# A change to a kernel

A Trainium2 kernel in raw Bass. Each change is traced through the code before it is run; then its result is given, and at the end why.

## The inputs

From the reference program:

~~~python
D_MODEL = 1024
BATCH = 1
SEQ = 512
DEPTH = 2
N_META = 16
EXPAND = 2
D_INNER = EXPAND * D_MODEL
N_A = DEPTH // 2
N_B = DEPTH - N_A
GLA_HEADS = 4
GLA_DK_TOTAL = D_INNER // 2
GLA_HEAD_K = GLA_DK_TOTAL // GLA_HEADS
GLA_HEAD_V = D_INNER // GLA_HEADS
GLA_GATE_RANK = 16
GLA_GATE_NORMALIZER = 16.0
GLA_CHUNK = 16
GLA_IN_COLS = 2 * GLA_DK_TOTAL + D_INNER + GLA_GATE_RANK + D_INNER
FOX_HEADS = 16
FOX_HEAD_DIM = D_INNER // FOX_HEADS
FOX_BLOCK = 128
FOX_IN_COLS = 2 * D_INNER
KV_COLS = 2 * D_INNER + FOX_HEADS
RMS_EPS = 1e-6
NEG_INF = -1e30
kernel_name = "gla_fox_yoco_meta_hybrid"
_drawn_inputs = setup_inputs
def setup_inputs(seed: int = 0) -> dict:
    key = jax.random.key(seed)
    ks = jax.random.split(key, 16)
    f32 = jnp.float32
    nrm = lambda k, shape, scale: jax.random.normal(k, shape, f32) * scale
    return {
        "x": nrm(ks[0], (BATCH, SEQ, D_MODEL), 1.0),
        "meta_tokens": nrm(ks[1], (N_META, D_MODEL), 1.0),
        "norm_g": 1.0 + nrm(ks[2], (DEPTH, D_MODEL), 0.02),
        "gla_w_in": nrm(ks[3], (N_A, D_MODEL, GLA_IN_COLS), D_MODEL ** -0.5),
        "gla_w_gate_up": nrm(ks[4], (N_A, GLA_GATE_RANK, GLA_DK_TOTAL), GLA_GATE_RANK ** -0.5),
        "gla_b_gate": nrm(ks[5], (N_A, GLA_DK_TOTAL), 0.02),
        "gla_head_norm_g": 1.0 + nrm(ks[6], (N_A, GLA_HEAD_V), 0.02),
        "gla_w_out": nrm(ks[7], (N_A, D_INNER, D_MODEL), 0.5 * D_INNER ** -0.5),
        "kv_norm_g": 1.0 + nrm(ks[8], (D_MODEL,), 0.02),
        "fox_w_kv": nrm(ks[9], (D_MODEL, KV_COLS), D_MODEL ** -0.5),
        "fox_b_forget": nrm(ks[10], (FOX_HEADS,), 0.02),
        "fox_w_in": nrm(ks[11], (N_B, D_MODEL, FOX_IN_COLS), D_MODEL ** -0.5),
        "fox_w_out": nrm(ks[12], (N_B, D_INNER, D_MODEL), 0.5 * D_INNER ** -0.5),
        "final_norm_g": 1.0 + nrm(ks[13], (D_MODEL,), 0.02),
    }
def setup_inputs(seed=0):
    import zlib
    import numpy as np
    out = dict(_drawn_inputs(seed))
    spreads = {}
    factors = {'norm_g': 4.274,
     'gla_b_gate': 8.0,
     'gla_head_norm_g': 8.0,
     'kv_norm_g': 8.0,
     'fox_b_forget': 8.0,
     'final_norm_g': 2.746}
    for name, (base, spread) in spreads.items():
        noise = np.random.default_rng([zlib.crc32(name.encode()), seed]).standard_normal(out[name].shape)
        drawn = base * np.exp(spread * noise) if base else spread * noise
        out[name] = __import__('jax').numpy.asarray(drawn.astype(out[name].dtype))
    for name, factor in factors.items():
        out[name] = (out[name] * factor).astype(out[name].dtype)
    return out
~~~

## The kernel

This version passes the check below. Parts that the changes do not touch are left out, as marked.

~~~python
import concourse.bass as bass
from concourse import mybir
from contextlib import ExitStack
F32 = mybir.dt.float32
F32R = mybir.dt.float32r
I32 = mybir.dt.int32
ALU = mybir.AluOpType
ACT = mybir.ActivationFunctionType
AX = mybir.AxisListType
P = 128
D_MODEL = 1024
D_INNER = 2 * D_MODEL
# ... lines 13 to 15 left out
HALF = T // 2
KT = D_MODEL // P
# ... lines 18 to 20 left out
CH = 1024
GLA_HEADS = 4
GLA_DK, GLA_DV = D_INNER // 2 // GLA_HEADS, D_INNER // GLA_HEADS
CT, VT = GLA_DK // P, GLA_DV // P
# ... lines 25 to 29 left out
YT = D_INNER // P
EPS = 1e-6
LO_RING, HI_RING = 6, 4
# ... lines 33 to 62 left out
S0, NS = 2, 15
# ... lines 64 to 68 left out
FIRST_STRIPS = ["Q00", "Q01", "K00", "K01", "V00", "R00", "V01", "R01", "V02", "R02", "V03", "R03"]
GP = [(x, h) for h in range(1, GLA_HEADS) for x in "qkvrws"]
GP_STRIPS = {"q": ("Q", 0, 1), "k": ("K", 0, 1), "v": ("V", 1, 0), "r": ("R", 1, 0), "w": ("V", 3, 2), "s": ("R", 3, 2)}
GP_BANK = {1: 2, 6: 2, 7: 2, 2: 3, 5: 0, 3: 0, 4: 1}
GP_ORDER = []
for _n in range(len(GP)):
    GP_ORDER += [(1, _n)] + ([(3, _n - 1)] if _n else []) + [(p, _n) for p in (2, 6, 5, 7, 4)]
GP_ORDER += [(3, len(GP) - 1)]
GP_AT = {x: i + 1 for i, x in enumerate(GP_ORDER)}
T_AT = {0: 1, 2: 2, 1: 3, 3: 4}
GP_OUT, GP_OUT_W = ("11", "22", "21", "12"), ("22", "21", "11", "12")
def pair(x, h):
    return GP.index((x, h))
# ... lines 82 to 88 stand in the diff
                "V02", "G10", "G11", "R02", "X01", "A00", "V03", "A01", "X02", "R03", "A02", "X03"]
    first = [f"A{h - 1}3", f"X{h}0"]
    gates = [f"G{h + 1}{t}" for t in range(CT)] if h + 1 < GLA_HEADS else []
    return (first + gates + [f"X{h}1", f"A{h}0", f"A{h}1", f"X{h}2", f"A{h}2", f"X{h}3"]
            + ([f"A{h}3"] if h + 1 == GLA_HEADS else []))
def strassen(h):
    return S0 <= h < NS
# ... lines 96 to 131 left out
    elif _job[0] in "XG" or _job in ("K00", "LOWF"):
# ... lines 133 to 149 left out
CHUNKS = (FIRST_STRIPS + [c for n in range(len(GP)) for c in pair_chunks(n)] + [f"W{d}{half}" for d in range(KT) for half in "ab"]
# ... lines 151 to 153 left out
CHUNK = {c: n for n, c in enumerate(CHUNKS)}
def loaded(c):
    return c[0] != "e" and not (c[0] == "s" and c[2] in "456") and not (c[0] == "p" and c[3] == "e")
LOADED = [c for c in CHUNKS if loaded(c)]
AT = {c: n for n, c in enumerate(LOADED)}
LOADS = [sum(loaded(CHUNKS[m]) for m in range(n % LO_RING, n + 1, LO_RING)) for n in range(len(CHUNKS))]
# ... lines 160 to 177 left out
def program(nc, xT, consts, vecs, w_low, w_up, w_all, w_f, out, rows_out):
    with ExitStack() as c:
        def sb(name, shape, dt=F32, on=c):
            return on.enter_context(nc.sbuf_tensor(name, shape, dt))
        def sem(name):
            return c.enter_context(nc.semaphore(name))
# ... lines 184 to 195 left out
        with ExitStack() as one:
            y = sb("y", [P, YT, T], F32, one)
            raw = sb("raw", [P, LO_RING, CH], F32, one)
        y_lo = sb("y_lo", [P, YT, T], F32R)
        w_lo = sb("w_lo", [P, LO_RING, CH], F32R)
        w_hi = sb("w_hi", [P, HI_RING, CH], F32R)
# ... lines 202 to 206 left out
        with ExitStack() as one:
            rstd = sb("rstd", [P, T], F32, one)
        rstd_lo = sb("rstd_lo", [P, T], F32R)
# ... lines 210 to 213 left out
        th = sb("th", [P, 3, KT // 2, HALF], F32R)
# ... lines 215 to 218 left out
        with ExitStack() as one:
# ... lines 220 to 227 left out
            s2 = sb("s2", [P, CT, T], F32, one)
# ... lines 229 to 280 left out
                    s1_hi = sb("s1_hi", [P, CH // 2], F32R, three)
# ... lines 282 to 299 left out
        GP_X = {1: (part_of(xh, 0, 0), part_of(xl, 0, 0)), 2: (part_of(xh, 1, 0), part_of(xl, 1, 0)), 3: (part_of(xh, 1, 1), part_of(xl, 1, 1)),
                5: (th[:, 0], part_of(tl, 0, 0)), 6: (th[:, 1], part_of(tl, 0, 1)), 7: (th[:, 2], part_of(tl, 1, 0)),
                4: (part_of(xh, 0, 1), part_of(tl, 1, 1))}
        def four(ap):
            return ap.rearrange("p (k n) -> p k n", n=P)
# ... lines 305 to 313 stand in the diff
        def pair_to(n):
            x, h = GP[n]
# ... lines 316 to 371 left out
        h_loaded = [sem(f"h_loaded{k}") for k in range(KT)]
        w_loaded = [sem(f"w_loaded{n}") for n in range(LO_RING)]
        ones_loaded = sem("ones_loaded")
        first_loaded, set_hi, half_lo = (sem(n) for n in ("first_loaded", "set_hi", "half_lo"))
        vec_loaded, low_loaded, cst_loaded, up_loaded, f_loaded, stored = (
            sem(n) for n in ("vec_loaded", "low_loaded", "cst_loaded", "up_loaded", "f_loaded", "stored"))
        hi_made, lo_made = sem("hi_made"), sem("lo_made")
        job_done, half_done, sums_done, score_done, rtok_done, prob_done = (
            sem(n) for n in ("job_done", "half_done", "sums_done", "score_done", "rtok_done", "prob_done"))
        xh_made, xl_made, squared, added, rooted, rstd_made, rtok_made = (
            sem(n) for n in ("xh_made", "xl_made", "squared", "added", "rooted", "rstd_made", "rtok_made"))
        low_made, zeroed, stack_zeroed, g_stack_zeroed, glow_copied, glow_summed, glow_hi, glow_lo, up_lo, up_stacked = (
# ... lines 384 to 390 stand in the diff
        masked, ghi_made, glo_made, hsq_made, hacc_made, y_made, yn_made, yhi_made, ylo_made = (
            sem(n) for n in ("masked", "ghi_made", "glo_made", "hsq_made", "hacc_made", "y_made", "yn_made", "yhi_made", "ylo_made"))
        h_made, zh_made, zl_made, x2g_made, x2_normed, x2h_made, x2l_made = (
            sem(n) for n in ("h_made", "zh_made", "zl_made", "x2g_made", "x2_normed", "x2h_made", "x2l_made"))
        t_made, thi_made, tlo_made, sum_made, s1hi_made, s1lo_made, prod_done = (
            sem(n) for n in ("t_made", "thi_made", "tlo_made", "sum_made", "s1hi_made", "s1lo_made", "prod_done"))
        copied, out_made, y_kept, y_back = (sem(n) for n in ("copied", "out_made", "y_kept", "y_back"))
        sq_made, acc_made = sem("sq_made"), sem("acc_made")
        sum_hi, sum_lo = sem("sum_hi"), sem("sum_lo")
        norm_spread, diag_made = sem("norm_spread"), sem("diag_made")
        tail_summed, tail_rooted, tail_root, tail_diag, tail_spread, tail_turned, row_act, row_dve, stored_act = (
            sem(n) for n in ("tail_summed", "tail_rooted", "tail_root", "tail_diag", "tail_spread", "tail_turned", "row_act", "row_dve", "stored_act"))
        f_copied, f_sum, f_logit, f_act, cum_done, cum_made, sums_kept, sub_made, pads = (
            sem(n) for n in ("f_copied", "f_sum", "f_logit", "f_act", "cum_done",
                             "cum_made", "sums_kept", "sub_made", "pads"))
        sub_loaded = [sem(f"sub_loaded{b}") for b in range(NBLK)]
        kf_made, khi_made, klo_made, qhi_made, qlo_made, biased = (
            sem(n) for n in ("kf_made", "khi_made", "klo_made", "qhi_made", "qlo_made", "biased"))
# ... lines 409 to 458 left out
        def wait_chunk_used(eng, n):
            name = CHUNKS[n]
            if name[0] == "p":
                eng.wait_ge(prod_done, GP_AT[({"a": 2, "e": 3, "b": 4}[name[3]], int(name[1:3]))])
            elif name[0] == "u":
                g, part = int(name[1]), int(name[2])
                if part < VH - 1:
                    eng.wait_ge(u_used, (VH - 1) * g + part + 1)
                else:
                    eng.wait_ge(job_done, JOB[f"u{g}"] + 1)
            elif name[0] in "rqe" and strassen(int(name[1:])):
                eng.wait_ge(prod_done, made(int(name[1:]), {"r": 2, "e": 3, "q": 4}[name[0]]))
            elif name[0] == "s":
                eng.wait_ge(prod_done, tail_made(int(name[1]), ("n1", "n", "m1", "m", "5", "6", "3")[int(name[2])]))
            elif name[0] not in "Ww":
                eng.wait_ge(job_done, JOB[name] + 1)
            elif name[2] == "b":
                eng.wait_ge(job_done, JOB[name[0:2]] + 1)
            else:
                eng.wait_ge(half_done, int(name[1]) + 1 if name[0] == "W" else KT + 1 + min(int(name[1]), 3))
# ... lines 479 to 482 left out
        def _(sp):
            def load(n):
                if n >= LO_RING:
                    wait_chunk_used(sp, n - LO_RING)
                sp.dma_start(raw[:, n % LO_RING, :], w_all[AT[CHUNKS[n]]]).then_inc(w_loaded[n % LO_RING], 16)
            for k in range(KT):
                sp.dma_start(hT[:, k, :], xT[:, k, :]).then_inc(h_loaded[k], 16)
                if k == 0:
                    sp.dma_start(raw[:, 0, 0:CH // 2], w_all[0, :, 0:CH // 2]).then_inc(first_loaded, 16)
                if k == 2:
                    sp.dma_start(raw[:, 0, CH // 2:CH], w_all[0, :, CH // 2:CH]).then_inc(w_loaded[0], 16)
            load(1)
            sp.dma_start(ones, consts[:, C_ONES:C_ALL]).then_inc(ones_loaded, 16)
            load(2)
            sp.dma_start(cst[:, 0:C_ONES], consts[:, 0:C_ONES]).then_inc(cst_loaded, 16)
            load(3)
# ... lines 499 to 501 left out
            for r in (R_HI, R_MID):
# ... lines 503 to 522 stand in the diff
                else:
                    sp.wait_ge(g_cum, CT * GLA_HEADS + 1)
# ... lines 525 to 536 left out
            for n in range(4, len(CHUNKS)):
                if n in spread:
                    spread_sums(spread[n])
                if n == CHUNK["W2b"]:
                    sp.wait_ge(prod_done, len(GP_ORDER))
# ... lines 542 to 555 left out
                if n == back:
                    sp.wait_ge(prod_done, made(NS - 1, PRODUCTS[-1]))
# ... lines 558 to 560 left out
                if n == CHUNK[f"r{FOX_HEADS - 1}"] + LO_RING:
                    done(sp, f"r{FOX_HEADS - 1}")
                    sp.wait_ge(zhi_made, YT // 2 + 1)
# ... lines 564 to 570 stand in the diff
                sp.wait_ge(final_made, d // 2 + 1)
# ... lines 572 to 578 left out
        def _(pool):
            nc.gpsimd.memset(y_lo[0:R_ALL, 12:15, :].bitcast(F32), 0.0).then_inc(g_stack_zeroed, 1)
# ... lines 581 to 586 left out
            def first_weight_sums():
# ... lines 588 to 590 left out
                s2, s4 = raw[:, e % LO_RING, 0:CH // 2], raw[:, e % LO_RING, CH // 2:CH]
                for n in (r, q):
                    pool.wait_ge(w_loaded[n % LO_RING], 16 * LOADS[n])
# ... lines 594 to 597 left out
                nc.gpsimd.tensor_tensor(s2, s1_raw[:], w11, ALU.add).then_inc(sum_made, 1)
                pool.wait_ge(sum_made, 3)
                nc.gpsimd.tensor_tensor(s4, s2, w12, ALU.add).then_inc(sum_made, 1)
            def later_weight_sums(h):
                i = h - S0
                r, e = CHUNK[f"r{h}"], CHUNK[f"e{h}"]
                w11, w12 = raw[:, r % LO_RING, 0:CH // 2], raw[:, r % LO_RING, CH // 2:CH]
                s2, s4 = raw[:, e % LO_RING, 0:CH // 2], raw[:, e % LO_RING, CH // 2:CH]
                pool.wait_ge(sum_made, 4 * i + 2)
                wait_chunk_used(pool, e - LO_RING)
                nc.gpsimd.tensor_tensor(s2, s1_raw[:], w11, ALU.add).then_inc(sum_made, 1)
                pool.wait_ge(sum_made, 4 * i + 3)
# ... lines 610 to 628 stand in the diff
                if h + 1 < FOX_HEADS:
                    mask_sums(h + 1)
                if S0 < h + 2 < NS:
                    later_weight_sums(h + 2)
        @block.scalar
        def _(act):
            def split(n):
                if n >= len(CHUNKS):
                    return
                name = CHUNKS[n]
                if name[0] == "s" and name[2] in "456":
                    i = int(name[2]) - 4
                    act.wait_ge(sum_made, tail_sum(int(name[1]), (1, 3, 4)[i]))
                    wait_chunk_used(act, n - HI_RING)
                    nc.scalar.activation(w_hi[:, n % HI_RING, 0:SW], s_raw[:, i], ACT.Copy).then_inc(hi_made, 1)
                    return
                if name[0] == "s" and name[2] == "0":
# ... lines 646 to 652 stand in the diff
                            act.wait_ge(s3_sum, 16 * (int(name[1:3]) + 1))
                elif name[0] == "e":
                    act.wait_ge(sum_made, 4 * (int(name[1:]) - S0 + 1))
                else:
                    act.wait_ge(w_loaded[n % LO_RING], 16 * LOADS[n])
                    if name[0] == "q" and strassen(int(name[1:])):
# ... lines 659 to 664 stand in the diff
            hi_next = [CHUNK[f"W{KT - 1}b"] + AHEAD + 1]
            def split_to(name):
                while hi_next[0] <= CHUNK[name]:
                    split(hi_next[0])
# ... lines 669 to 831 left out
            def y_high(h):
                act.wait_ge(score_done, GLA_HEADS)
# ... lines 834 to 836 left out
            def keep(n, i):
                act.wait_ge(prod_done, GP_AT[((1, 6, 7)[i], n)])
# ... lines 839 to 841 left out
            def s1_high(n):
                if n == len(GP):
                    return
                act.wait_ge(s1_sum, 16 * (n + 1))
                if n:
                    act.wait_ge(prod_done, GP_AT[(5, n - 1)])
                else:
                    done(act, "R03")
# ... lines 850 to 855 stand in the diff
                    nc.scalar.activation(part_of(xh, 0, 1), sums_raw[3], ACT.Copy).then_inc(xh_made, 1)
                else:
                    nc.scalar.activation(th[:, n], sums_raw[n], ACT.Copy).then_inc(xh_made, 1)
            def tokens_high(k, t):
                nc.scalar.activation(part_of(xh, k, t), part_of(hT, k, t), ACT.Copy).then_inc(xh_made, 1)
            for h in range(GLA_HEADS):
                if h == 0:
# ... lines 863 to 885 left out
                    gla_square(0, 0)
                    gla_values_hi(0, 1)
                    gate_log(1)
                    split(CHUNK["p00a"])
                    gla_gate(0, 2)
                    gla_square(0, 1)
                    gla_values_hi(0, 2)
                    token_sums_high(0)
# ... lines 894 to 900 stand in the diff
                    gla_square(0, 2)
# ... lines 902 to 908 left out
                    token_sums_high(3)
                    continue
                else:
# ... lines 912 to 967 stand in the diff
                if h + 1 < GLA_HEADS:
                    gate_abs(h + 1, 0)
# ... lines 970 to 976 stand in the diff
                    y_high(0)
# ... lines 978 to 987 stand in the diff
                gla_square(h, 1)
                gla_values_hi(h, 2)
                keep(n, 1)
                s1_high(n + 1)
# ... lines 992 to 998 stand in the diff
            gla_square(3, 3)
            head_sum_hi(3)
            split(CHUNK["W1a"])
            root("h3", GLA_DV)
            ahead("W0a")
            ahead("W0b")
# ... lines 1005 to 1279 left out
        def _(dve):
            def split(n):
                if n >= len(CHUNKS):
                    return
# ... lines 1284 to 1290 stand in the diff
                        wait_chunk_used(dve, n - LO_RING)
                        nc.vector.tensor_tensor(w_lo[:, n % LO_RING, 0:SW], s_raw[:, i - 4], w_hi[:, n % HI_RING, 0:SW].bitcast(F32), ALU.subtract).then_inc(lo_made, 1)
                        return
# ... lines 1294 to 1299 stand in the diff
                split(CHUNK[name] + AHEAD)
            lo_next = [CHUNK["u00"]]
            def split_to(name):
                while lo_next[0] <= CHUNK[name]:
                    split(lo_next[0])
                    lo_next[0] += 1
            def tt(out, a, b, op, made):
                nc.vector.tensor_tensor(out, a, b, op).then_inc(made, 1)
# ... lines 1308 to 1368 left out
            def gate_logs(h):
                dve.wait_ge(g_act, 4 * h + 4)
                dve.wait_ge(g_min, 2 * h + 2)
                tt(s2[:], s2[:], s1[:], ALU.subtract, g_log)
            def gate_sum(h, t):
                dve.wait_ge(g_log, h + 1)
                nc.vector.tensor_tensor_scan(b_[:, t, :], reset, s2[:, t, :], 0.0, ALU.mult, ALU.add).then_inc(g_cum, 1)
# ... lines 1376 to 1513 left out
            def y_low(h):
# ... lines 1515 to 1547 stand in the diff
                if x != "a":
                    split(CHUNK[f"p{n:02d}{x}"])
                    return
                m = CHUNK[f"p{n:02d}a"]
                tt(w_lo[:, m % LO_RING, CH // 2:CH], raw[:, m % LO_RING, CH // 2:CH], w_hi[:, m % HI_RING, CH // 2:CH].bitcast(F32), ALU.subtract, lo_made)
            def pair_out(n, name):
                x, h = GP[n]
                a, b = pair_to(n)
                product, u, i = {"11": (2, u1, 0), "22": (5, u3[:], 2), "21": (4, u3[:], 2), "12": (3, u2, 1)}[name]
                dve.wait_ge(copied, 3 * n + i + 1)
                dve.wait_ge(prod_done, GP_AT[(product, n)])
# ... lines 1559 to 1569 left out
            def tokens_low(k, t, n):
                dve.wait_ge(xh_made, KT + n)
                tt(part_of(xl, k, t), part_of(hT, k, t), part_of(xh, k, t).bitcast(F32), ALU.subtract, xl_made)
            def token_sums_low(c, k, t, hi, n, used):
                dve.wait_ge(xh_made, KT + n)
                if used:
                    dve.wait_ge(xl_made, KT + used)
                dve.wait_ge(xn_made, KT + 4)
                tt(part_of(tl, k, t), sums_raw[c], hi.bitcast(F32), ALU.subtract, xl_made)
# ... lines 1579 to 1582 left out
            def token_sum(c):
                b11, b12, b21, b22 = (part_of(hT, k, t) for k in range(2) for t in range(2))
                if c == 0:
                    dve.wait_ge(xn_made, KT)
                    dve.wait_ge(glow_lo, 1)
                    dve.wait_ge(up_stacked, 16 * 3)
                    tt(sums_raw[0], b11, b12, ALU.subtract, xn_made)
                elif c == 2:
                    tt(sums_raw[2], b22, b12, ALU.subtract, xn_made)
                elif c == 1:
                    dve.wait_ge(xn_made, KT + 2)
                    nc.vector.scalar_tensor_tensor(sums_raw[1], sums_raw[2], -1.0, b11, op0=ALU.mult, op1=ALU.subtract).then_inc(xn_made, 1)
                else:
                    dve.wait_ge(xn_made, KT + 3)
                    tt(sums_raw[3], sums_raw[1], b21, ALU.add, xn_made)
# ... lines 1598 to 1602 left out
            for h in range(GLA_HEADS):
                if h == 0:
# ... lines 1605 to 1649 left out
                    gate_min(1, 0)
                    norm_tokens(KT - 1)
                    gate_min(1, 1)
                    token_sum(0)
                    gla_out(0, 0)
                    gla_values_lo(0, 1)
                    token_sum(2)
                    gla_gate(0, 2)
                    token_sum(1)
                    gla_out(0, 1)
                    gla_values_lo(0, 2)
                    head_add(0, 1)
                    token_sum(3)
                    gate_logs(1)
                    token_sums_low(1, 0, 1, th[:, 1], 3, 0)
                    first_low(0)
                    pair_low(0, "a")
                    done(dve, "R03")
                    tokens_low(0, 0, 4)
                    gla_gate(0, 3)
                    gla_out(0, 2)
                    gla_values_lo(0, 3)
                    tokens_low(1, 0, 5)
                    head_add(0, 2)
# ... lines 1674 to 1681 stand in the diff
                    else:
# ... lines 1683 to 1685 left out
                    pair_low(n, "b")
                    if h == 1:
# ... lines 1688 to 1693 stand in the diff
                    if h == 1:
                        gate_sum(h, 0)
                        gate_sum(h, 1)
                        difs_first(h)
                        difs_second(h)
                    pair_out(n, "22")
# ... lines 1700 to 1734 stand in the diff
                    mul_qc(h)
# ... lines 1736 to 1754 stand in the diff
                    gate_min(h + 1, 1)
                pair_out(n, "21")
                pair_out(n, "11")
                if h:
                    half_inverse(h - 1, 0)
                    half_inverse(h - 1, 1)
# ... lines 1761 to 1771 stand in the diff
                if h + 1 == GLA_HEADS:
                    y_low(1)
                else:
                    gate_logs(h + 1)
                    gate_sum(h + 1, 0)
# ... lines 1777 to 1780 left out
                gla_values_lo(h, 2)
# ... lines 1782 to 1787 stand in the diff
                    difs_first(h + 1)
                    difs_second(h + 1)
                pair_out(n, "22")
# ... lines 1791 to 1796 stand in the diff
            head_add(3, 2)
# ... lines 1798 to 1801 left out
            split(CHUNK["W1a"])
# ... lines 1803 to 1878 left out
            def first_sums(h):
                dve.wait_ge(prod_done, made(h, 6))
                dve.wait_ge(copied, 3 * len(GP) + h - S0 + 1)
# ... lines 1882 to 1886 left out
            def second_sums(h):
                dve.wait_ge(prod_done, made(h, 7))
# ... lines 1889 to 1893 left out
                dve.wait_ge(prod_done, made(h, 4))
                dve.wait_ge(out_made, output(h, "m"))
                tt(fkf[:, 0:HS], bank(2, 0, HS), fkf[:, 0:HS], ALU.add, out_made)
            def last_sum_of(h):
                dve.wait_ge(prod_done, made(h, 3))
                dve.wait_ge(out_made, output(h, "m"))
                tt(fsr(h)[:, HS:SEQ], bank(0, 0, HS), first, ALU.add, out_made)
            def sum_lo_first(h):
                dve.wait_ge(s1hi_made, len(GP) + h - S0 + 1)
                dve.wait_ge(sum_made, 4 * (h - S0) + 3)
                tt(s1_lo[:], s1_raw[:], s1_hi[:].bitcast(F32), ALU.subtract, s1lo_made)
            def end_values_first_sum(g):
                parts = end_groups(g)
# ... lines 1907 to 2293 left out
        def _(pe):
# ... lines 2295 to 2466 left out
            def pair_weights(n, product):
                if product == 5:
                    pe.wait_ge(s1lo_made, n + 1)
                    low = gs1(n)[1]
                    return [(gs1_hi[:, k // 2, k % 2 * P:(k % 2 + 1) * P], low[:, k * P:(k + 1) * P]) for k in range(KT // 2)]
# ... lines 2472 to 2478 stand in the diff
                hi, low = four(w_hi[:, m % HI_RING, c]), four(w_lo[:, m % LO_RING, c])
                return [(hi[:, k, :], low[:, k, :]) for k in range(KT // 2)]
            def gp(product, n):
                w = pair_weights(n, product)
                if n == 0:
                    hi, lo = {1: (4, 2), 2: (5, 3), 6: (3, 1), 5: (1, 4), 7: (2, 5), 3: (6, 6), 4: (7, 7)}[product]
                    pe.wait_ge(xh_made, KT + hi)
                    pe.wait_ge(xl_made, KT + lo)
                if product == 1:
                    if n:
                        pe.wait_ge(copied, 3 * n)
                    else:
                        pe.wait_ge(vt_made, 4)
                        pe.wait_ge(strip_made, 8)
# ... lines 2493 to 2728 left out
            def product(o, w, k0, x):
# ... lines 2730 to 2923 left out
        elif name[0] in "Ww":
            half_rows = name[-1] == "b"
            chunks.append(rows(wo1 if name[0] == "W" else wo2, CH * half_rows, KT, n * P, P))
        elif name[0] in "QKVRp":
# ... lines 2928 to 2976 left out
~~~

## The check

Each version is built for the chip and then run in the instruction-level simulator with its race detector on. The run must end, and the outputs must be finite and agree with the reference within bounds. A version can fail by a data race, a semaphore race, a deadlock, NaN or inf, wrong values, a read of memory that it has not written, or a refusal by the build. The simulator fills memory that was never written with NaN and refuses most reads of bytes that still belong to an earlier tile.

## Change 1, to the kernel above

~~~diff
--- before.py
+++ after.py
@@ -82,7 +82,7 @@
 def gp_out_at(n, name):
     return len(GP_OUT) * n + (GP_OUT_W if GP[n][0] == "w" else GP_OUT).index(name) + 1
 def pair_chunks(n):
-    return [f"p{n:02d}{x}" for x in "aeb"]
+    return [f"p{n:02d}{x}" for x in "abe"]
 def gla_jobs(h):
     if h == 0:
         return ["Q00", "Q01", "K00", "G00", "G01", "K01", "V00", "R00", "X00", "V01", "R01",
@@ -305,9 +305,12 @@
         gs1_hi = xl[:, 0:2, HALF:HALF + 2 * P]
         u1, u2 = x_raw[:, 2, HALF:T], x_raw[:, 3, HALF:T]
         def gs1(n):
-            if n % 2 == 0:
+            if n % 3 == 0:
                 return s1_even[:], s1_even_lo[:]
-            return rstd[:, 0:CH // 2], rstd_lo[:, 0:CH // 2]
+            if n % 3 == 1:
+                return rstd[:, 0:CH // 2], rstd_lo[:, 0:CH // 2]
+            row = 11 if GP[n][1] < GLA_HEADS - 1 else 14
+            return y[:, row, 0:CH // 2], y_lo[:, row, 0:CH // 2]
         def pair_raw(n, x):
             c = raw[:, CHUNK[f"p{n:02d}{x}"] % LO_RING, :]
             return c[:, 0:CH // 2], c[:, CH // 2:CH]
@@ -384,7 +387,8 @@
             sem(n) for n in ("low_made", "zeroed", "stack_zeroed", "g_stack_zeroed", "glow_copied", "glow_summed", "glow_hi", "glow_lo", "up_lo", "up_stacked"))
         strip_made, vt_made, silu_made, vhi_made, vlo_made = (
             sem(n) for n in ("strip_made", "vt_made", "silu_made", "vhi_made", "vlo_made"))
-        s1_loaded, s1_sum, s3_sum, s24_made = (sem(n) for n in ("s1_loaded", "s1_sum", "s3_sum", "s24_made"))
+        s1_loaded, s2_loaded, s4_loaded = (sem(n) for n in ("s1_loaded", "s2_loaded", "s4_loaded"))
+        s1_sum, s2_sum, s3_sum, s4_sum = (sem(n) for n in ("s1_sum", "s2_sum", "s3_sum", "s4_sum"))
         xn_made, whole_made = (sem(n) for n in ("xn_made", "whole_made"))
         g_act, g_min, g_log, g_cum, dif_made, exp_made, mul_made = (
             sem(n) for n in ("g_act", "g_min", "g_log", "g_cum", "dif_made", "exp_made", "mul_made"))
@@ -503,20 +507,45 @@
                 sp.dma_start(up_stack[r:r + RANK, :].bitcast(F32), up_h.bitcast(F32)).then_inc(up_stacked, 16)
             sp.wait_ge(up_lo, 1)
             sp.dma_start(up_stack[R_LO:R_LO + RANK, :].bitcast(F32), up_l.bitcast(F32)).then_inc(up_stacked, 16)
-            def load_pair(m):
-                n, x = int(CHUNKS[m][1:3]), CHUNKS[m][3]
-                if x == "a":
-                    load(m)
-                elif x == "b":
-                    if n == 1:
-                        sp.wait_ge(strip_made, 8)
-                        sp.wait_ge(xn_made, KT)
-                    elif n:
-                        sp.wait_ge(prod_done, GP_AT[(5, n - 2)])
-                    if n:
-                        sp.wait_ge(s1_sum, 16 * n)
-                    sp.dma_start(gs1(n)[0], w_all[AT[f"p{n:02d}b"], :, 0:CH // 2]).then_inc(s1_loaded, 16)
-                    load(m)
+            def load_s1(n):
+                if n == 1:
+                    sp.wait_ge(strip_made, 8)
+                    sp.wait_ge(xn_made, KT)
+                elif n == 2:
+                    sp.wait_ge(xl_made, KT + 7)
+                elif n > 2:
+                    sp.wait_ge(prod_done, GP_AT[(5, n - 3)])
+                if n:
+                    sp.wait_ge(s1_sum, 16 * n)
+                sp.dma_start(gs1(n)[0], w_all[AT[f"p{n:02d}b"], :, 0:CH // 2]).then_inc(s1_loaded, 16)
+            def load_s2(n):
+                m = CHUNK[f"p{n:02d}e"]
+                if n < 2:
+                    wait_chunk_used(sp, m - LO_RING)
+                else:
+                    sp.wait_ge(prod_done, GP_AT[(6, n - 2)])
+                if n:
+                    sp.wait_ge(s2_sum, 16 * n)
+                sp.dma_start(pair_raw(n, "e")[0], w_all[AT[f"p{n:02d}a"], :, 0:CH // 2]).then_inc(s2_loaded, 16)
+            def load_s4(n):
+                m = CHUNK[f"p{n:02d}e"]
+                wait_chunk_used(sp, m - LO_RING)
+                if n:
+                    sp.wait_ge(s4_sum, 16 * n)
+                sp.dma_start(pair_raw(n, "e")[1], w_all[AT[f"p{n:02d}a"], :, CH // 2:CH]).then_inc(s4_loaded, 16)
+            def load_pair(n):
+                load(CHUNK[f"p{n:02d}a"])
+                load_s2(n)
+                if n == 0:
+                    load_s1(0)
+                elif n == 1:
+                    load_s1(1)
+                elif n + 1 < len(GP):
+                    load_s1(n + 1)
+                load(CHUNK[f"p{n:02d}b"])
+                load_s4(n)
+                if n == 1:
+                    load_s1(2)
             def spread_sums(h):
                 if h:
                     sp.wait_ge(biased, NBLK * h)
@@ -564,7 +593,8 @@
                     for r in range(2 * QR):
                         sp.dma_start(yr[:, r, :], y_keep[r]).then_inc(y_back, 16)
                 if CHUNKS[n][0] == "p":
-                    load_pair(n)
+                    if CHUNKS[n][3] == "a":
+                        load_pair(int(CHUNKS[n][1:3]))
                 elif loaded(CHUNKS[n]):
                     load(n)
             for d in range(0, KT, 2):
@@ -610,19 +640,36 @@
                 nc.gpsimd.tensor_tensor(s4, s2, w12, ALU.add).then_inc(sum_made, 1)
             def ptt(out, a, b, op, made):
                 nc.gpsimd.tensor_tensor(out, a, b, op).then_inc(made, 1)
-            def pair_sums(n):
+            def first_sum(n):
+                pool.wait_ge(s1_loaded, 16 * (n + 1))
+                pool.dma_start(gs1(n)[0], w_all[AT[f"p{n:02d}b"], :, CH // 2:CH], accum_op=ALU.add).then_inc(s1_sum, 16)
+            def second_sum(n):
+                pool.wait_ge(s2_loaded, 16 * (n + 1))
+                pool.wait_ge(s1_sum, 16 * (n + 1))
+                pool.dma_start(pair_raw(n, "e")[0], gs1(n)[0], accum_op=ALU.add).then_inc(s2_sum, 16)
+            def third_sum(n):
                 b = CHUNK[f"p{n:02d}b"]
-                from_a, from_b = (w_all[AT[f"p{n:02d}{x}"]] for x in "ab")
-                s1_ = gs1(n)[0]
-                s3 = raw[:, b % LO_RING, 0:CH // 2]
-                pool.wait_ge(s1_loaded, 16 * (n + 1))
-                pool.dma_start(s1_, from_b[:, CH // 2:CH], accum_op=ALU.add).then_inc(s1_sum, 16)
                 pool.wait_ge(w_loaded[b % LO_RING], 16 * LOADS[b])
                 if n:
                     pool.wait_ge(s3_sum, 16 * n)
-                pool.dma_start(s3, from_a[:, 0:CH // 2], accum_op=ALU.add).then_inc(s3_sum, 16)
-            for n in range(len(GP)):
-                pair_sums(n)
+                pool.dma_start(pair_raw(n, "b")[0], w_all[AT[f"p{n:02d}a"], :, 0:CH // 2], accum_op=ALU.add).then_inc(s3_sum, 16)
+            def fourth_sum(n):
+                pool.wait_ge(s4_loaded, 16 * (n + 1))
+                pool.wait_ge(s2_sum, 16 * (n + 1))
+                pool.dma_start(pair_raw(n, "e")[1], pair_raw(n, "e")[0], accum_op=ALU.add).then_inc(s4_sum, 16)
+            first_sum(0)
+            second_sum(0)
+            third_sum(0)
+            fourth_sum(0)
+            first_sum(1)
+            for n in range(1, len(GP)):
+                second_sum(n)
+                if n > 1 and n + 1 < len(GP):
+                    first_sum(n + 1)
+                third_sum(n)
+                fourth_sum(n)
+                if n == 1:
+                    first_sum(2)
             mask_sums(0)
             first_weight_sums()
             for h in range(FOX_HEADS):
@@ -646,7 +693,7 @@
                     act.wait_ge(sum_made, tail_sum(int(name[1]), 2))
                 if name[0] == "p":
                     if name[3] == "e":
-                        act.wait_ge(s24_made, 2 * (int(name[1:3]) + 1))
+                        act.wait_ge(s4_sum, 16 * (int(name[1:3]) + 1))
                     else:
                         act.wait_ge(w_loaded[n % LO_RING], 16 * LOADS[n])
                         if name[3] == "b":
@@ -659,6 +706,9 @@
                         act.wait_ge(sum_made, 4 * (int(name[1:]) - S0) + 2)
                 if n >= HI_RING:
                     wait_chunk_used(act, n - HI_RING)
+                if name[0] == "p" and name[3] == "e":
+                    nc.scalar.activation(w_hi[:, n % HI_RING, CH // 2:CH], raw[:, n % LO_RING, CH // 2:CH], ACT.Copy).then_inc(hi_made, 1)
+                    return
                 nc.scalar.activation(w_hi[:, n % HI_RING, :], raw[:, n % LO_RING, :], ACT.Copy).then_inc(hi_made, 1)
             def ahead(name):
                 split(CHUNK[name] + AHEAD)
@@ -850,6 +900,11 @@
                 nc.scalar.activation(gs1_hi, two(gs1(n)[0]), ACT.Copy).then_inc(s1hi_made, 1)
             def pair_high(n, x):
                 split(CHUNK[f"p{n:02d}{x}"] if n < len(GP) else CHUNK["W0a" if x == "a" else "W0b"])
+            def second_high(n):
+                m = CHUNK[f"p{n:02d}e"]
+                act.wait_ge(s2_sum, 16 * (n + 1))
+                wait_chunk_used(act, m - HI_RING)
+                nc.scalar.activation(w_hi[:, m % HI_RING, 0:CH // 2], raw[:, m % LO_RING, 0:CH // 2], ACT.Copy).then_inc(s1hi_made, 1)
             def token_sums_high(n):
                 act.wait_ge(xn_made, KT + T_AT[n])
                 if n == 3:
@@ -894,7 +949,7 @@
                     token_sums_high(2)
                     token_sums_high(1)
                     gla_value(0, 3)
-                    pair_high(0, "e")
+                    second_high(0)
                     act.wait_ge(xn_made, KT)
                     done(act, "R03")
                     tokens_high(0, 0)
@@ -912,56 +967,63 @@
                     n = pair("q", h)
                     if h > 1:
                         gla_gate(h - 1, 2)
+                    if h > 1:
+                        second_high(n)
                     keep(n, 0)
                     pair_high(n, "b")
                     if h > 1:
                         gla_gate(h - 1, 3)
                     keep(n, 1)
+                    pair_high(n, "e")
                     pair_high(n + 1, "a")
                     gla_square(h - 1, 3)
                     s1_high(n + 1)
                     head_sum_hi(h - 1)
                     keep(n, 2)
                     decay_qd(h)
-                    pair_high(n + 1, "e")
                     decay_kd(h)
                     n = pair("k", h)
+                    second_high(n)
                     keep(n, 0)
                     pair_high(n, "b")
                     decay_32(h)
                     keep(n, 1)
+                    pair_high(n, "e")
                     pair_high(n + 1, "a")
                     s1_high(n + 1)
                     decay_64(h)
                     keep(n, 2)
-                    pair_high(n + 1, "e")
                     n = pair("v", h)
+                    second_high(n)
                     keep(n, 0)
                     pair_high(n, "b")
                     decay_kb(h)
                     decay_qb(h)
                     keep(n, 1)
+                    pair_high(n, "e")
                     pair_high(n + 1, "a")
                     s1_high(n + 1)
                     decays_last(h)
                     keep(n, 2)
-                    pair_high(n + 1, "e")
                     root(f"h{h - 1}", GLA_DV)
                     n = pair("r", h)
+                    second_high(n)
                     keep(n, 0)
                     pair_high(n, "b")
                     keep(n, 1)
+                    pair_high(n, "e")
                     pair_high(n + 1, "a")
                     s1_high(n + 1)
                     gla_values_hi(h, 0)
                     keep(n, 2)
-                    pair_high(n + 1, "e")
                     gla_gate(h, 0)
                 n = pair("w", h)
+                second_high(n)
                 keep(n, 0)
                 gla_scores_hi(h)
                 gla_gate(h, 1)
                 pair_high(n, "b")
+                pair_high(n, "e")
                 pair_high(n + 1, "a")
                 keep(n, 1)
                 s1_high(n + 1)
@@ -970,7 +1032,6 @@
                 keep(n, 2)
                 if h + 1 < GLA_HEADS:
                     gate_abs(h + 1, 1)
-                pair_high(n + 1, "e")
                 if h + 1 < GLA_HEADS:
                     gate_exp(h + 1)
                 else:
@@ -978,10 +1039,12 @@
                 n = pair("s", h)
                 gla_square(h, 0)
                 gla_values_hi(h, 1)
+                second_high(n)
                 keep(n, 0)
                 if h + 1 < GLA_HEADS:
                     gate_log(h + 1)
                 pair_high(n, "b")
+                pair_high(n, "e")
                 pair_high(n + 1, "a")
                 if h + 1 == GLA_HEADS:
                     y_high(1)
@@ -992,7 +1055,7 @@
                 gla_square(h, 2)
                 keep(n, 2)
                 gla_values_hi(h, 3)
-                pair_high(n + 1, "e")
+            split(CHUNK["W0b"])
             gla_gate(3, 2)
             gla_gate(3, 3)
             y_high(2)
@@ -1284,7 +1347,7 @@
                 name = CHUNKS[n]
                 dve.wait_ge(hi_made, n + 1)
                 if name[0] == "p":
-                    dve.wait_ge(*((s3_sum, 16 * (int(name[1:3]) + 1)) if name[3] == "b" else (s24_made, 2 * (int(name[1:3]) + 1))))
+                    dve.wait_ge(*((s3_sum, 16 * (int(name[1:3]) + 1)) if name[3] == "b" else (s4_sum, 16 * (int(name[1:3]) + 1))))
                 if name[0] == "s":
                     p, i = int(name[1]), int(name[2])
                     if i > 3:
@@ -1294,6 +1357,9 @@
                     dve.wait_ge(sum_made, tail_sum(p, (2, 1, 3, 4)[i]))
                 if name[0] == "r" and strassen(int(name[1:])):
                     dve.wait_ge(sum_made, 4 * (int(name[1:]) - S0 + 1))
+                if name[0] == "p" and name[3] == "e":
+                    tt(w_lo[:, n % LO_RING, CH // 2:CH], raw[:, n % LO_RING, CH // 2:CH], w_hi[:, n % HI_RING, CH // 2:CH].bitcast(F32), ALU.subtract, lo_made)
+                    return
                 nc.vector.tensor_tensor(w_lo[:, n % LO_RING, :], raw[:, n % LO_RING, :], w_hi[:, n % HI_RING, :].bitcast(F32),
                                         ALU.subtract).then_inc(lo_made, 1)
             def ahead(name):
@@ -1515,33 +1581,25 @@
                 for i in range(4 * h, 4 * h + 4):
                     dve.wait_ge(yhi_made, i + 1)
                     tt(y_lo[:, i, :], y[:, i, :], y_hi[:, i, :].bitcast(F32), ALU.subtract, ylo_made)
-            def second_sum(n):
-                m = CHUNK[f"p{n:02d}e"]
-                wait_chunk_used(dve, m - LO_RING)
-                dve.wait_ge(w_loaded[(m - 1) % LO_RING], 16 * LOADS[m - 1])
-                dve.wait_ge(s1_sum, 16 * (n + 1))
-                tt(pair_raw(n, "e")[0], gs1(n)[0], pair_raw(n, "a")[0], ALU.add, s24_made)
-            def fourth_sum(n):
-                dve.wait_ge(s24_made, 2 * n + 1)
-                s2, s4 = pair_raw(n, "e")
-                tt(s4, s2, pair_raw(n, "a")[1], ALU.add, s24_made)
             def first_low(n):
                 if n == len(GP):
                     split(CHUNK["W0a"])
                     return
-                second_sum(n)
-                fourth_sum(n)
                 dve.wait_ge(hi_made, CHUNK[f"p{n:02d}a"] + 1)
-                dve.wait_ge(s24_made, 2 * n + 2)
                 m = CHUNK[f"p{n:02d}a"]
                 tt(w_lo[:, m % LO_RING, 0:CH // 2], raw[:, m % LO_RING, 0:CH // 2], w_hi[:, m % HI_RING, 0:CH // 2].bitcast(F32), ALU.subtract, half_lo)
             def s1_low(n):
                 if n == len(GP):
                     return
-                dve.wait_ge(s1hi_made, n + 1)
-                dve.wait_ge(s24_made, 2 * n + 1)
+                dve.wait_ge(s1hi_made, 2 * n + (1 if n else 2))
+                dve.wait_ge(s2_sum, 16 * (n + 1))
                 raw_, low = gs1(n)
                 tt(two(low), two(raw_), gs1_hi.bitcast(F32), ALU.subtract, s1lo_made)
+            def second_low(n):
+                dve.wait_ge(s1hi_made, 2 * n + (2 if n else 1))
+                dve.wait_ge(s4_sum, 16 * (n + 1))
+                m = CHUNK[f"p{n:02d}e"]
+                tt(w_lo[:, m % LO_RING, 0:CH // 2], raw[:, m % LO_RING, 0:CH // 2], w_hi[:, m % HI_RING, 0:CH // 2].bitcast(F32), ALU.subtract, half_lo)
             def pair_low(n, x):
                 if n == len(GP):
                     return
@@ -1674,8 +1732,9 @@
                     continue
                 else:
                     n = pair("q", h)
-                    pair_low(n, "e")
-                    s1_low(n)
+                    second_low(n)
+                    if h == 1:
+                        s1_low(n)
                     if h == 1:
                         token_sums_low(0, 0, 0, th[:, 0], 1, 2)
                         token_sums_low(2, 1, 0, th[:, 2], 2, 3)
@@ -1688,6 +1747,7 @@
                         tokens_low(1, 1, 6)
                         token_sums_low(3, 1, 1, part_of(xh, 0, 1), 7, 6)
                     pair_out(n, "11")
+                    pair_low(n, "e")
                     first_low(n + 1)
                     gla_out(h - 1, 3)
                     head_add(h - 1, 3)
@@ -1700,35 +1760,37 @@
                     pair_out(n, "21")
                     head_sum_lo(h - 1)
                     pair_low(n + 1, "a")
-                    pair_low(n + 1, "e")
                     s1_low(n + 1)
                     n = pair("k", h)
+                    second_low(n)
                     pair_out(n - 1, "12")
                     pair_low(n, "b")
                     pair_out(n, "11")
                     difs_third(h)
                     mul_qd(h)
                     mul_q32(h)
+                    pair_low(n, "e")
                     first_low(n + 1)
                     pair_out(n, "22")
                     pair_out(n, "21")
                     pair_low(n + 1, "a")
-                    pair_low(n + 1, "e")
                     s1_low(n + 1)
                     difs_last(h)
                     n = pair("v", h)
+                    second_low(n)
                     pair_out(n - 1, "12")
                     pair_low(n, "b")
                     pair_out(n, "11")
                     mul_q64(h)
+                    pair_low(n, "e")
                     first_low(n + 1)
                     pair_out(n, "22")
                     pair_out(n, "21")
                     pair_low(n + 1, "a")
-                    pair_low(n + 1, "e")
                     s1_low(n + 1)
                     mul_qj(h)
                     n = pair("r", h)
+                    second_low(n)
                     pair_out(n - 1, "12")
                     pair_low(n, "b")
                     pair_out(n, "11")
@@ -1736,19 +1798,21 @@
                     gla_values_lo(h, 0)
                     muls_far(h)
                     muls_k(h)
+                    pair_low(n, "e")
                     first_low(n + 1)
                     pair_out(n, "22")
                     pair_out(n, "21")
                     pair_low(n + 1, "a")
-                    pair_low(n + 1, "e")
                     s1_low(n + 1)
                 n = pair("w", h)
+                second_low(n)
                 gla_mask(h)
                 pair_out(n - 1, "12")
                 gla_scores_lo(h)
                 pair_low(n, "b")
                 if h + 1 < GLA_HEADS:
                     gate_min(h + 1, 0)
+                pair_low(n, "e")
                 first_low(n + 1)
                 pair_out(n, "22")
                 if h + 1 < GLA_HEADS:
@@ -1761,11 +1825,11 @@
                     head_row(h - 1, 0)
                     head_row(h - 1, 1)
                 pair_low(n + 1, "a")
-                pair_low(n + 1, "e")
                 s1_low(n + 1)
                 if h + 1 == GLA_HEADS:
                     y_low(0)
                 n = pair("s", h)
+                second_low(n)
                 gla_out(h, 0)
                 gla_values_lo(h, 1)
                 pair_out(n - 1, "12")
@@ -1782,6 +1846,7 @@
                 head_add(h, 1)
                 pair_out(n, "11")
                 pair_low(n, "b")
+                pair_low(n, "e")
                 first_low(n + 1)
                 if h + 1 < GLA_HEADS:
                     gate_sum(h + 1, 1)
@@ -1791,6 +1856,7 @@
                 pair_out(n, "21")
                 gla_values_lo(h, 3)
                 pair_low(n + 1, "a")
+                s1_low(n + 1)
             split(CHUNK["W0b"])
             pair_out(len(GP) - 1, "12")
             gla_out(3, 2)
@@ -2472,7 +2538,9 @@
                 x, half = {1: ("a", 0), 2: ("a", 1), 6: ("e", 0), 3: ("e", 1), 7: ("b", 0), 4: ("b", 1)}[product]
                 m = CHUNK[f"p{n:02d}{x}"]
                 if product == 1:
-                    pe.wait_ge(half_lo, n + 2)
+                    pe.wait_ge(half_lo, 2 * n + 2)
+                elif product == 6:
+                    pe.wait_ge(half_lo, 2 * n + 3)
                 else:
                     pe.wait_ge(lo_made, m + 1)
                 c = slice(half * CH // 2, (half + 1) * CH // 2)
~~~

### Trace

1. Hunks in order.
- `pair_chunks`: order becomes a, b, e.
- `gs1`: third buffer, `y`/`y_lo` row 11 or 14.
- Semaphores: `s24_made` goes; `s2_loaded`, `s4_loaded`, `s2_sum`, `s4_sum` come.
- SP: `load_s1`, `load_s2`, `load_s4`, and a loop calling `load_pair` on "a" only.
- Pool: four accumulating DMAs per pair.
- ACT `split`: "e" waits `s4_sum` and writes only the second half; new `second_high` writes the first half and increments `s1hi_made`; the calls move.
- DVE: `split` for "e" does the second half; `second_sum`/`fourth_sum` go; `second_low` increments `half_lo`; `s1_low` waits on new counts; the calls move.
- PE: `half_lo` waits become `2 * n + 2` and `2 * n + 3`.

2. Memory layout. `y` and `raw` sit on the stack `one`, closed before `y_lo` and `w_lo` are allocated, so raw and low forms appear to share bytes (likewise `rstd` and `rstd_lo`). A low form then overwrites its raw form, so every raw reader must finish first. `second_low` overwrites s2 after `s4_sum`, whose DMA read s2. `s1_low` waits `s2_sum`, whose DMA read s1. The halves of chunk "a" are no longer read by DVE sums; the Pool DMAs take them from `w_all`. These overwrites are ordered.

3. Raw ring, six slots. Chunk p00a is 12, b 13, e 14, p01a 15, p01b 16, p01e 17. Pair n reuses the slots of pair n-2. `load_s2(n)` waits for product 6 of n-2, the last reader of that half of `w_lo`; product 6 waits on `second_low`, hence on `s4_sum`. `load_s4` waits for product 3 of n-2. For n = 0 the wait is on chunk 8 (V02), for n = 1 on chunk 11 (R03). The ring is covered.

4. High ring, four slots. e_n is 3n+2 past the base and displaces b_{n-1}; both `second_high` and `split` wait for product 4 of n-1. a_n displaces e_{n-2} (product 3), b_n displaces a_{n-1} (product 2). `wait_chunk_used` takes these from the chunk name, so the new order gives the right waits.

5. `half_lo`. An initial 1 is implied by the old `n + 2`. Then `first_low(0)` gives 2, `second_low(0)` 3, `first_low(1)` 4, `second_low(1)` 5. At n = 17 these are 36 and 37. They equal `2 * n + 2` and `2 * n + 3`.

6. `hi_made` and `lo_made` count chunks in order. ACT issues b, e, then the next a in every pair; DVE does b, e, then the next a. At n = 17, `first_low(18)` splits W0a after `pair_low(17, "e")`, and W0b follows. The removed `pair_high(n + 1, "e")` that gave W0b is replaced by `split(CHUNK["W0b"])`. These counts hold.

7. Can the loads and sums deadlock? SP at n = 0 issues a, s2, s1, b, s4; Pool runs first, second, third, fourth, `first_sum(1)`. At n = 1, SP issues a, s2(1), s1(1), b, s4(1), s1(2); Pool waits in a compatible order. s1(2) needs `xl_made` KT+7: four `tokens_low` and three `token_sums_low`, all done by DVE within pair 0, before any need of pair 2. At n = 8, s1(9) waits for product 5 of 6, issued long before; DVE's `second_low(8)` needs `s4_sum`, which needs product 3 of 6, issued just after product 1 of 7. At n = 17 there is no s1(18). No cycle shows in the printed lines.

8. Third s1 buffer: n = 2, 5, 8, 11 use row 11, n = 14, 17 row 14. Reuse waits for product 5 of n-3. Row 11 belongs to head 2, whose `gla_out(2, 3)` follows `pair_out(12, "11")`, which waits for product 2 of 12, after product 5 of 11. `gla_out(3, 2)` follows `pair_out(17, "12")`. The other occupants of these rows are partly in left-out lines, so nothing rests on this point.

9. `s1hi_made` in the pair phase. `second_high(0)` is the first increment if `s1_high(0)` follows it, matching the waits 1 and 2. Then `s1_high(1)` is 3 = 2·1+1 and `second_high(1)` is 4 = 2·1+2. At n = 17: 35 and 36. The local waits agree.

10. Does anything after the pairs use this semaphore? `sum_lo_first` does, and no hunk touches it: `dve.wait_ge(s1hi_made, len(GP) + h - S0 + 1)`. `len(GP)` is 18. Before, one increment per pair gave 18 at the end, so h = 2 waited for 19, the first fox high copy. Now the pairs end at 36. h = 2 asks 19, h = 8 asks 25, h = 14 asks 31. All are met before the fox phase begins.

11. Does another line in that function order the read? The next wait is `sum_made` at `4 * (h - S0) + 3`; for h = 2 that is 3. Increment 3 is Pool's `tensor_tensor(s2, s1_raw[:], w11, ...)`, behind `sum_made` 2 and `wait_chunk_used`; it says s1_raw has been read, not that its high copy exists. The function then reads `s1_hi[:].bitcast(F32)`, allocated apart from `gs1_hi`, and writes `s1_lo`. The removed guarantee was the only printed one for this `s1_hi`. The Trainium skill's architecture page says the engines run in parallel and synchronise only through semaphores, and that unsynced access to the same memory is a real hazard. The s1_hi writer and the DVE calls around `sum_lo_first` are left out, so an indirect order through `hi_made` cannot be excluded, though none is printed.

12. `s1lo_made` still gets one increment per pair: h = 1 keeps its own `s1_low(0)`, and the "s" section now calls `s1_low(n + 1)`, returning at 18. It therefore does not share the offset error.

13. Forecast. The pair phase balances in the printed lines. The doubled `s1hi_made` leaves the fox wait 18 counts behind, so DVE can read `s1_hi` before or while the high copy is written, for every fox head using the scheme. The race detector should report this first; stale or unwritten values would follow from the same cause.

Verdict before the run: it fails with a data race (chance of passing: 10 in 100).

### Result

The version failed with a data race.

~~~text
RaceCondition: Single-core race (core 0)
READ(s1_hi) without proper synchronization with prior op WRITE(s1_hi) which is Activation instruction #504, but this READ is only synchronized with Activation instructions through #503.
Prior Instruction I-2266 : ACT Activation wait:S[sum_made]>=1 out=[dt.float32r@s1_hi_set:[[512, 128], [1, 512]]] in=[dt.float32@s1_raw_set:[[512, 128], [1, 512]], 0, 1, 0] func=ActivationFunctionType.Copy  update:S[s1hi_made]++1
Current Instruction I-4630 : DVE TensorTensor wait:S[sum_made]>=3 out=[dt.float32r@s1_lo_set:[[512, 128], [1, 512]]] in=[dt.float32@s1_raw_set:[[512, 128], [1, 512]], dt.float32@s1_hi_set:[[512, 128], [1, 512]]] op=AluOpType.subtract  update:S[s1lo_made]++1
~~~

## Trying a fix

Steps 10 and 11 found this fault. The unsynchronised read of `s1_hi` by I-4630, with `sum_made` at 3, is `sum_lo_first(2)`; I-2266 is the high copy it needs. Its `s1hi_made` wait must count two increments per pair: 37, not 19.

~~~diff
--- before.py
+++ after.py
@@ -1966,5 +1966,5 @@
                 tt(fsr(h)[:, HS:SEQ], bank(0, 0, HS), first, ALU.add, out_made)
             def sum_lo_first(h):
-                dve.wait_ge(s1hi_made, len(GP) + h - S0 + 1)
+                dve.wait_ge(s1hi_made, 2 * len(GP) + h - S0 + 1)
                 dve.wait_ge(sum_made, 4 * (h - S0) + 3)
                 tt(s1_lo[:], s1_raw[:], s1_hi[:].bitcast(F32), ALU.subtract, s1lo_made)
~~~

The pairs leave `s1hi_made` at 36, so h = 2 now waits for 37 and h = 14 for 49, each the copy of its own head. A deadlock for want of increments would need fewer than that, and the count in the trace gives none fewer in the pair phase. The remaining risk is a left-out wait on `s1hi_made` or `half_lo` with an old total, or a later race that the stopped run never reached. Chance of passing: 86 in 100.

The patched version passed the check.

The pass confirms the doubled pair total: with the new threshold the read of `s1_hi` is ordered, and no later fault shows. It proves nothing of a chip, where the patched version was not run. The patch cures the fault: each wait asks for its own head's copy. That the fox phase adds one increment per head rests on left-out lines; the message shows it for h = 2, and the pass bears out the rest in the simulator only. It gives up no part of the change, and only an overlap that was the race. No other printed wait has this slip.

## Why change 1 failed

A wait on a shared count by itself orders a read after its producer only if its threshold cannot be met before the producer has finished. The rule rests on the Trainium skill's architecture overview: engines run in parallel and synchronise only through semaphores. Before the change, one increment per pair made `len(GP) + h - S0 + 1` exactly that head's copy; with two per pair, the pairs alone meet it. A chip could therefore take stale `s1_hi` into `s1_lo` (not run).

The trace in hindsight. The forecast before the first run was right. Steps 10 and 11 decided it. Step 7's "four `tokens_low` and three `token_sums_low`" is reversed: the printed calls are three `tokens_low` and four `token_sums_low`; the total of seven stands.

Step 2's "the Pool DMAs take them from `w_all`" is wrong for s2 and s4: SP's `load_s2` and `load_s4` load those halves from `w_all`, Pool's `second_sum` and `fourth_sum` add SBUF data to them, and only `third_sum` takes a half of chunk "a" from `w_all` on Pool. Step 11's "behind `sum_made` 2 and `wait_chunk_used`" quotes `later_weight_sums`, which starts at h = 3; for h = 2 increment 3 comes from `first_weight_sums`, where the lines before it are partly left out.

Step 11's doubt about an indirect order through `hi_made` is settled for this pair of instructions by the message. Step 8 and the `s1_high(0)` order in step 9 rested on left-out lines; the patched version's pass supports them in the simulator only.

To carry over. When a change adds increments to an existing semaphore, recompute every wait on it, including those in later phases that the diff does not show, because a threshold left too low can be met before the increment it is meant for, and then does not order the read after that producer.
